# A change to a kernel

A Trainium2 kernel in raw Bass. Each change is traced through the code before it is run; then its result is given, and at the end why.

## The inputs

From the reference program:

~~~python
D_MODEL = 2048
BATCH = 1
SEQ = 256
DEPTH = 1
HG_HEADS = 8
HG_KDIM = 128
HG_VDIM = 128
HG_QF = HG_HEADS * HG_KDIM
HG_WIDTH = HG_HEADS * HG_VDIM
HG_CHUNK = 64
AT_HEADS = 16
AT_KV_HEADS = 2
AT_HEAD_DIM = 64
AT_GROUP = AT_HEADS // AT_KV_HEADS
AT_WIDTH = AT_HEADS * AT_HEAD_DIM
AT_KV_WIDTH = AT_KV_HEADS * AT_HEAD_DIM
WINDOW = 128
BLOCK = 128
D_FF = 4 * D_MODEL
EPS = 1e-6
SPLIT_SIZES = (HG_QF, HG_QF, HG_WIDTH, HG_WIDTH, AT_WIDTH, AT_KV_WIDTH, AT_KV_WIDTH, D_MODEL, D_MODEL)
D_IN = sum(SPLIT_SIZES)
N_DIFF_HEADS = 8
DIFF_QK_DIM = 64
DIFF_V_DIM = 2 * DIFF_QK_DIM
N_DSA_HEADS = 8
DSA_HEAD_DIM = 128
N_IDX_HEADS = 16
IDX_DIM = 64
INDEX_TOPK = 256
D_FF_2 = ((8 * D_MODEL // 3 + 255) // 256) * 256
ROPE_THETA = 500000.0
ROPE_FRACTION = 4
Q_BLOCK = 128
ADA_CHUNKS = 6
RMS_EPS = 1e-6
DIFF_Q = N_DIFF_HEADS * 2 * DIFF_QK_DIM
DIFF_K = N_DIFF_HEADS * 2 * DIFF_QK_DIM
DIFF_V = N_DIFF_HEADS * DIFF_V_DIM
DSA_Q = N_DSA_HEADS * DSA_HEAD_DIM
IDX_K = IDX_DIM
def setup_inputs(seed=0):
    out = dict(first_inputs(seed))
    for name, value in second_inputs(seed + 1).items():
        if name != "x":
            out[name + "_2"] = value
    return out
def setup_inputs(seed=0):
    import zlib
    import numpy as np
    out = dict(_drawn_inputs(seed))
    spreads = {}
    factors = {'q_norm': 3.48,
     'k_norm': 3.366,
     'sinks': 6.792,
     'g_attn_pre_2': 3.259,
     'g_attn_post_2': 4.676,
     'g_ffn_pre_2': 3.479,
     'g_ffn_post_2': 4.841,
     'lambda_q1_2': 64.0,
     'lambda_k1_2': 200.0,
     'lambda_q2_2': 4.103,
     'g_diff_sub_2': 5.543}
    for name, (base, spread) in spreads.items():
        noise = np.random.default_rng([zlib.crc32(name.encode()), seed]).standard_normal(out[name].shape)
        drawn = base * np.exp(spread * noise) if base else spread * noise
        out[name] = __import__('jax').numpy.asarray(drawn.astype(out[name].dtype))
    for name, factor in factors.items():
        out[name] = (out[name] * factor).astype(out[name].dtype)
    return out
~~~

## The kernel

This version passes the check below. Parts that the changes do not touch are left out, as marked.

~~~python
from contextlib import ExitStack
import numpy as np
import concourse.bass as bass
from concourse import mybir
F32 = mybir.dt.float32
F32R = mybir.dt.float32r
I32 = mybir.dt.int32
ACT = mybir.ActivationFunctionType
ALU = mybir.AluOpType
AX = mybir.AxisListType
P = 128
T = 256
# ... lines 13 to 26 left out
HALF = 1024
KT_PANEL = 4
class Layer:
    def __init__(self, before, steps, wide=None):
# ... lines 31 to 46 left out
WH_SLOTS = 4
# ... lines 48 to 66 left out
ADA_SUMMED = {at_half: m for m, (at_half, _) in enumerate(ADA_SUMS_AT)}
ADA_BEFORE = {L4.panel + 4: 0, LF1.panel + 4: 1, **{LF1.panel + 32 * c + 36: 2 * c + 3 for c in range(4)}}
RAW_SLOTS = 4
PANEL_INC = 64
N_VECTORS = 15
N_SMALL = 10
def build(nc, x, norm_mix, w_in, lb_logits, hg_norm, q_norm, k_norm, sinks, w_hg_out, w_at_out,
          w_out, norm_ffn, w_up, w_down, c_2, positions_2, w_ada_2, b_ada_2, g_attn_pre_2,
          g_attn_post_2, g_ffn_pre_2, g_ffn_post_2, w_in_2, lambda_q1_2, lambda_k1_2, lambda_q2_2,
          lambda_k2_2, g_diff_sub_2, w_o_2, w_gate_2, w_up_2, w_down_2,
          k_ident, k_dup, k_sel, k_spread, k_rot, k_invf, k_alibi, k_causal, k_hmask, k_scan, out):
    xt_spill = nc.dram_tensor("xt_spill", (P, ND * T), F32, kind="Internal").ap()
    row_spill = nc.dram_tensor("row_spill", (2, D), F32, kind="Internal").ap()
    gate_spill = nc.dram_tensor("gate_spill", (8, P, 4 * T), F32, kind="Internal").ap()
    ctx = ExitStack()
    with ctx:
        base = 16512
        def at(name, shape, dt, kb):
            return nc.alloc_sbuf_tensor_at(name, shape, dt, offset=base + int(kb * 1024))
        raw = at("raw", [P, RAW_SLOTS, 2048], F32, 0)
        wh = at("wh", [P, WH_SLOTS, HALF], F32R, 32)
        wl = at("wl", [P, WH_SLOTS, HALF], F32R, 48)
        hs = at("hs", [P, ND, 2 * T], F32R, 64)
        xt = at("xt", [P, ND, T], F32, 96)
        ada_w = at("ada_w", [P, 2, 1024], F32, 112)
        ada_acc = at("ada_acc", [P, 1024], F32, 120)
        z = at("z", [P, 48, T], F32, 124)
        xin = at("xin", [P, 2, D], F32, 124)
        xn = at("xn", [P, 2, D], F32, 140)
        ff = at("ff", [P, 16, 2 * T], F32R, 124)
        ohg = at("ohg", [P, 8, 2 * T], F32R, 124)
        oat = at("oat", [P, 8, 2 * T], F32R, 140)
        te = at("te", [P, 4, T], F32, 172)
        ts = at("ts", [P, 4, T], F32, 176)
        gt = at("gt", [P, 4, T], F32, 180)
        sq_first = at("sq_first", [P, 2, 4, T], F32, 156)
        x_rows = at("x_rows", [P, 2, D], F32, 156)
        a_rows = at("a_rows", [P, 2, D], F32, 96)
        x_back = at("x_back", [P, 2, D], F32, 96)
        mix_rows = at("mix_rows", [P, 2, D], F32, 124)
        f_rows = at("f_rows", [P, 2, D], F32, 124)
        ff_rows = at("ff_rows", [P, 2, D], F32, 156)
        ga_row = at("ga_row", [P, D], F32, 148)
        gf_row = at("gf_row", [P, D], F32, 112)
        unused = at("unused", [P, 2, 512], F32, 180)
        ada_more = at("ada_more", [P, 2, 1024], F32, 184)
        mask = at("mask", [P, SC], F32, 192)
        trig = at("trig", [P, 2, 2, T], F32, 194)
        rot = at("rot", [P, 2, P], F32, 198)
        ident = at("ident", [P, P], F32, 199)
        sel = at("sel", [P, 2, 38], F32, 199.5)
        spread = at("spread", [20, 20 * 64], F32, 181)
        psq = at("psq", [P, 2, 2, T], F32, 188)
        ones = at("ones", [P, P], F32, 200)
        rstd = at("rstd", [P, 2, T], F32, 200.5)
        rows1 = at("rows1", [96, P], F32, 202.5)
        rows2 = at("rows2", [NCOL, P], F32, 203)
        dup = at("dup", [P, 2, P], F32, 202.5)
        cols = at("cols", [P, NCOL + 96], F32, 203.5)
        mod = at("mod", [P, 96], F32, 204.5)
        sm_cols = at("sm_cols", [P, 256], F32, 205)
        lam_in = at("lam_in", [P, 4, 64], F32, 206)
        ada_ring = [ada_w[:, 0, :], ada_w[:, 1, :], ada_more[:, 0, :], ada_more[:, 1, :]]
        bada = cols[:, NCOL:NCOL + 96]
        csil = sm_cols[:, 0:16]
        lbc, omlb = sm_cols[:, 16:24], sm_cols[:, 24:32]
        eps = sm_cols[:, 32:33]
        half_pi = sm_cols[:, 33:34]
        qgain = sm_cols[:, 34:35]
        gdiff = sm_cols[:, 35:36]
        neglam = sm_cols[:, 36:37]
        lamd = sm_cols[:, 38:40]
        lame = sm_cols[:, 40:42]
        invf = sm_cols[:, 42:44]
        sink_b = sm_cols[:, 44:60]
        x_sum, x_root = sm_cols[:, 60:62], sm_cols[:, 62:64]
        a1 = sm_cols[:, 64:80]
        ga = sm_cols[:, 80:96]
        a2 = sm_cols[:, 96:112]
        gf = sm_cols[:, 112:128]
        mx = sm_cols[:, 128:144].rearrange("p (b n) -> p b n", b=2)
        nmx = sm_cols[:, 144:160].rearrange("p (b n) -> p b n", b=2)
        su = sm_cols[:, 160:176].rearrange("p (b n) -> p b n", b=2)
        es = sm_cols[:, 176:192].rearrange("p (b n) -> p b n", b=2)
        rs = sm_cols[:, 192:208].rearrange("p (b n) -> p b n", b=2)
        mx4, nmx4, su4, es4, rs4 = (sm_cols[:, c:c + 16].rearrange("p (b n) -> p b n", b=4)
                                    for c in (128, 144, 160, 176, 192))
        row_sq = [sm_cols[:, 128 + 8 * i:136 + 8 * i] for i in range(4)]
        row_sum = [sm_cols[:, 160 + 2 * i:162 + 2 * i] for i in range(4)]
        row_root = [sm_cols[:, 168 + 2 * i:170 + 2 * i] for i in range(4)]
        m8 = sm_cols[:, 208:224].rearrange("p (b n) -> p b n", b=2)
        iw = sm_cols[:, 224:256].rearrange("p (b n) -> p b n", b=2)
        cum = at("cum", [P, 8, T], F32, 96)
        ea = at("ea", [P, 4, T], F32, 104)
        eb = at("eb", [P, 4, T], F32, 108)
        ec = at("ec", [P, 4, T], F32, 112)
        ed = at("ed", [P, 4, T], F32, 116)
        hmask = at("hmask", [P, T], I32, 120)
        scan1 = at("scan1", [P, T], F32, 121)
        dl = at("dl", [P, 4, 4], F32, 122)
        tok = at("tok", [P, 2, 4, P], F32, 172)
        att = at("att", [P, 2, T], F32, 176)
        st = at("st", [P, 2, 3, P], F32, 178)
        smw1 = at("smw1", [P, 4, 2, SC], F32, 96)
        gs = at("gs", [P, 4, T], F32, 168)
# ... lines 172 to 183 left out
        ps = ctx.enter_context(nc.psum_tensor("ps", [P, 8, 512], F32))
        sems = {}
        def sem(name):
            if name not in sems:
                sems[name] = ctx.enter_context(nc.semaphore(name))
            return sems[name]
# ... lines 190 to 203 left out
        def _(sp):
            slots = raw[:].rearrange("p s (k n) -> p s k n", k=KT_PANEL)
            def load(p, slot, parts):
                sp.wait_ge(wl_ready, 2 * p + 2)
                for n, (c0, width, src) in enumerate(parts):
                    inc = 16 if n < len(parts) - 1 else PANEL_INC - 16 * n
                    sp.dma_start(slots[:, slot, :, c0:c0 + width], src).then_inc(raw_loaded[slot], inc)
# ... lines 211 to 250 left out
            for s in range(11):
                for k in range(4):
                    w = ks(win2, k)
                    c0 = {0: 4352, 1: 4864}.get(s, (3072, 3584, 0, 512, 1024, 1536, 2048, 2560)[s - 3])
                    load(L7.panel + 4 * s + k, k, [(0, 512, w[:, :, c0:c0 + 512])] if s != 2 else
# ... lines 256 to 290 left out
        R_A, R_MIXED, R_F, R_FF = range(4)
        MIXED_EARLY = (range(0, 4), range(4, 8), range(8, 11), range(11, 14))
        FILL_MIX, FILL_MIXED, FILL_FFN, FILL_A, FILL_ATT, FILL_F = range(6)
        pair_norms = ([(Z_AQ + 2 * j, 0, 2 * j, qgain) for j in range(4)]
                      + [(Z_AK, 0, 8, feat(C_KN))] + [(Z_HI + 2 * j, 1, 2 * j, feat(C_HG)) for j in range(4)]
                      + [(Z_DV + 2 * j, 1, 2 * j, gdiff) for j in range(4)])
        PN_Q, PN_HG, PN_DIFF = range(0, 4), range(4, 9), range(9, 13)
        PN_SETS = [PN_Q, PN_HG, PN_DIFF]
        ropes = ([(Z_IQ + 2 * j, 2, 0) for j in range(4)] + [(Z_SK, 1, 1), (Z_IK, 1, 0)]
                 + [(Z_SQ + 2 * j, 2, 1) for j in range(4)] + [(2 * j, 2, 0) for j in range(8)])
        ROPE_AT = dict(zip((20, 22, 28, 29, 30, 31, 36, 38, 44, 46, 51, 53, 58, 59, 66, 68, 74, 75), range(18)))
        ROLL_AT = dict(zip((18, 20, 26, 27, 28, 29, 34, 36, 42, 44, 49, 51, 56, 57, 64, 66, 72, 73), range(18)))
        def roll_rows(w):
            n, heads = (8, (0, 64)) if w == 0 else (16, (0,))
            return [(h + a, h + n - a, n) for h in heads for a in (0, n)]
        def half(m):
            return slice(64 * (m % 2), 64 * (m % 2) + 64)
        def vsems(name):
            return {s: sem(f"{name}_{s}") for s in (
                "scored", "masked", "peaked", "maxed", "expd", "weighted", "turned", "pt_ready", "mixed", "out_hi")}
        SWA = vsems("swa")
        UNITS = range(8)
        GATE_HALVES = 64
        def unit_heads(u):
            return u // 2, (2 * (u % 2), 2 * (u % 2) + 1)
        DIFF, DSA = vsems("diff"), vsems("dsa")
        DSA_UNITS = {60 + 3 * u: u for u in range(4)}
        DIFF_UNITS = {76 + 2 * u: u for u in range(8)}
        SECOND_HALVES = 88
        def narrow_tile(i, n):
            if i < 8:
                return (Z_SQ, Z_SQ + 4, Z_DQ, Z_DQ + 4, Z_DK, Z_DK + 4, Z_DV, Z_DV + 4)[i] + n
            return 4 * (i - 8) + n
        def bank(t, n):
            return 4 * (t % 2) + n
        @block.tensor
        def _(pe):
            def step(p, dp, t, dt, tiles, rhs, panels=4, split=None, after={}):
                pe.wait_ge(tile_summed, 4 * (t + dt) + 4)
                last = len(tiles) - 1
                for h in range(2 * panels):
                    slot = (2 * p + h) % WH_SLOTS
                    if split is not None:
                        pe.wait_ge(split[0], split[1] + 2 * h + 2)
                    pe.wait_ge(wl_ready, 2 * (p + dp) + h + 9)
                    for n, (c0, m) in enumerate(tiles):
                        b = bank(t, n)
                        if h == 0 and n == 3 and p + dp in ADA_BEFORE:
                            pe.wait_ge(ada_read, ADA_BEFORE[p + dp] + 1)
                        for kk in range(2):
                            k = 2 * h + kk
                            end = k == 4 * panels - 1
                            x2 = rhs(n, k)
                            w0 = 512 * kk + c0
                            nc.tensor.matmul(ps[0:m, b, :], wh[:, slot, w0:w0 + m], x2, start=k == 0, stop=False)
                            mm = nc.tensor.matmul(ps[0:m, b, 0:T], wl[:, slot, w0:w0 + m], x2[:, 0:T],
                                                  start=False, stop=end)
                        if h == 2 * panels - 1 and n < last:
                            mm.then_inc(tile_done, 1 if n < last - 1 else 4 - last)
                    mm.then_inc(half_used, 1)
                    if 2 * (p + dp) + h in ADA_SUMMED:
                        ada_sums(ADA_SUMMED[2 * (p + dp) + h])
                    if h in after:
                        after[h]()
            def across(a, p, panels, b, lhs, split=None, after={}):
                last = 2 * panels - 1
                for h in range(2 * panels):
                    slot = (2 * p + h) % WH_SLOTS
                    if split is not None:
                        pe.wait_ge(split[0], split[1] + 2 * h + 2)
                    pe.wait_ge(wl_ready, 2 * p + h + 9)
                    for i in range(2):
                        sums = ps[:, b + i, :]
                        for kk in range(2):
                            k = 2 * h + kk
                            hi, lo = lhs(k, i * P), lhs(k, T + i * P)
                            w = slice(512 * kk, 512 * kk + 512)
                            nc.tensor.matmul(sums, hi, wh[:, slot, w], start=k == 0, stop=False)
                            nc.tensor.matmul(sums, hi, wl[:, slot, w], start=False, stop=False)
                            mm = nc.tensor.matmul(sums, lo, wh[:, slot, w], start=False, stop=k == 2 * last + 1)
                        if h == last and i == 0:
                            mm.then_inc(across_done, 1)
                    mm.then_inc(half_used, 1)
                    if 2 * p + h in ADA_SUMMED:
                        ada_sums(ADA_SUMMED[2 * p + h])
                    if h in after:
                        after[h]()
            def ada_sums(chunk):
                if chunk < 2:
                    pe.wait_ge(tile_summed, 4 * ((L4.step, LF1.step)[chunk] + 1) + 4)
                elif chunk >= 10:
                    pe.wait_ge(tile_summed, 4 * (LF2.step + 8 * (chunk - 9)) + 8)
                elif chunk % 2 == 0:
                    pe.wait_ge(tile_summed, 4 * (LF1.step + 2 * chunk) + 8)
                elif chunk < 9:
                    pe.wait_ge(across_summed, 4 * (chunk - 1))
                else:
                    pe.wait_ge(sem("hs_value"), ND)
                pe.wait_ge(ada_used, 16 * chunk + 20)
                b = ADA_SUMS_AT[chunk][1]
                for j in range(8):
                    mm = nc.tensor.matmul(ps[:, b, j:j + 1], ada_acc[:, j * P:(j + 1) * P], ones[:, 0:1],
                                          start=True, stop=True)
                mm.then_inc(ada_summed, 1)
            FULL = [(0, P), (P, P), (2 * P, P), (3 * P, P)]
            def from_hs(n, k):
                return hs[:, k, :]
            def ff_part(k, c0):
                return ff[:, k, c0:c0 + P]
            def ffn_sums():
                pe.wait_ge(tile_summed, 4 * (LF1.step + 1) + 4)
                pe.wait_ge(sem("squares_folded"), 2)
                for j in range(2):
                    if j:
                        pe.wait_ge(sem("squared"), 4)
                    for i in range(4):
                        mm = nc.tensor.matmul(ps[:, bank(LF1.step + 1, 0), 0:T], ones[:], sq_first[:, j, i, :],
                                              start=(j == 0 and i == 0), stop=(j == 1 and i == 3))
                mm.then_inc(sem("norm_summed"), 1)
            def rows_turn(f, j):
                src, b = (a_rows, f_rows)[f], 4 * f + j % 4
                pe.wait_ge(sem("rows_normed"), 8 * f + j // 2 * 2 + 2)
                if j >= 4:
                    pe.wait_ge(sem("hs_value"), ND * f + 2 * (j - 4) + 2)
                for a in range(2):
                    for i in range(2):
                        mm = nc.tensor.transpose(ps[:, b, a * T + i * P:a * T + (i + 1) * P],
                                                 src[:, i, (2 * j + a) * P:(2 * j + a + 1) * P], ident[:])
                mm.then_inc(sem("rows_turned"), 1)
            def turn_after(f, j):
                return lambda: rows_turn(f, j)
            def pair_sums(ns, b, part=None):
                for n in part or ns:
                    _, kind, row, _ = pair_norms[n]
                    pe.wait_ge(sem("pair_squared"), n + 1)
                    for a in range(2):
                        c = 18 - 2 * (row + a)
                        mm = nc.tensor.matmul(ps[0:20, b, 0:T], sel[:, kind, c:c + 20], psq[:, n % 2, a, :],
                                              start=(n == ns[0] and a == 0), stop=(n == ns[-1] and a == 1))
                    mm.then_inc(sem("pair_summed"), 1)
            def pair_spreads(ns, banks, part=None):
                pe.wait_ge(sem("set_inverted"), PN_SETS.index(ns) + 1)
                for i, n in enumerate(ns):
                    if part is not None and n not in part:
                        continue
                    if i >= len(banks):
                        pe.wait_ge(sem("pair_normed"), n - len(banks) + 1)
                    for a in range(2):
                        c = P * (pair_norms[n][2] + a)
                        mm = nc.tensor.matmul(ps[:, banks[i % len(banks)], a * T:(a + 1) * T],
                                              spread[:, c:c + P], rstd[0:20, 1, :], start=True, stop=True)
                    mm.then_inc(sem("pair_spread"), 1)
            def x_turns(src, t, b):
                for j in range(2):
                    mm = nc.tensor.transpose(ps[:, b, j * T + t * P:j * T + (t + 1) * P],
                                             src[:, t, (2 * b + j) * P:(2 * b + j + 1) * P], ident[:])
                return mm
            pe.wait_ge(sem("ident_loaded"), 16)
            for t in range(2):
                pe.wait_ge(x_loaded[t], 16)
                for b in range(7):
                    mm = x_turns(xin, t, b)
                    if t:
                        mm.then_inc(sem("x_turned"), 1)
            pe.wait_ge(vectors_loaded, 16 * N_VECTORS)
            nc.tensor.transpose(ps[:, 7, 0:96], rows1[:], ident[0:96, 0:96])
            nc.tensor.transpose(ps[:, 7, P:P + NCOL], rows2[:], ident[0:NCOL, 0:NCOL]
                                ).then_inc(sem("vectors_turned"), 1)
            pe.wait_ge(sem("cols_ready"), 2)
            for t in range(2):
                mm = x_turns(xin, t, 7)
            mm.then_inc(sem("x_turned"), 1)
            pe.wait_ge(sem("x_normed"), 2)
            for b in range(8):
                if b < 4:
                    pe.wait_ge(sem("xt_ready"), b + 1)
                else:
                    pe.wait_ge(sem("xt_ready_act"), b - 3)
                for t in range(2):
                    mm = x_turns(xn, t, b)
                mm.then_inc(sem("xn_turned"), 1)
            pe.wait_ge(sem("hs_lo"), 8)
            for s in range(2):
                if s:
                    pe.wait_ge(sem("hs_lo"), ND)
                step(4 * s, 0, s, 0, FULL, from_hs, split=(sem("hs_lo"), 0) if s == 0 else None)
            for i in range(1, 3):
                for s in range(2):
                    step(4 * s, 8 * i, s, 2 * i, FULL, from_hs)
            for s in range(6, 10):
                step(4 * s, 0, s, 0, FULL, from_hs)
            def query_sums():
                pe.wait_ge(tile_summed, 4 * 11 + 4)
                pair_sums(PN_Q, 4)
            step(40, 0, 10, 0, FULL[:2], from_hs, after={3: query_sums})
            def hg_turn(h):
                e = h % 4
                pe.wait_ge(sem("hg_prepared"), 4 * h + 4)
                if h == 0:
                    pe.wait_ge(sem("pair_normed"), 4)
                else:
                    pe.wait_ge(sem("hg_tok"), h)
# ... lines 493 to 600 left out
            def gate_step(s):
                p = LG.panel + 4 * s
                for h in range(8):
                    slot = (2 * p + h) % WH_SLOTS
                    pe.wait_ge(wl_ready, 2 * p + h + 9)
                    for n, (c0, m) in enumerate(FULL):
# ... lines 607 to 610 left out
                        for kk in range(2):
                            k = 2 * h + kk
                            w0 = 512 * kk + c0
                            sums = ps[:, n, 0:T]
                            nc.tensor.matmul(sums, wh[:, slot, w0:w0 + m], hs[:, k, 0:T], start=k == 0, stop=False)
                            nc.tensor.matmul(sums, wl[:, slot, w0:w0 + m], hs[:, k, 0:T], start=False, stop=False)
                            mm = nc.tensor.matmul(sums, wh[:, slot, w0:w0 + m], hs[:, k, T:2 * T], start=False,
# ... lines 618 to 627 left out
            for s in range(8):
                if s == 1:
                    pe.wait_ge(sem("gate_copied"), 32)
                step(LY.panel + 2 * s, 0, LY.step + s, 0, FULL, from_heads, panels=2)
# ... lines 632 to 794 left out
            def narrow_step(i):
# ... lines 796 to 798 left out
                for h in range(8):
                    slot = (2 * p + h) % WH_SLOTS
                    pe.wait_ge(wl_ready, 2 * p + h + 9)
                    for n, (c0, m) in enumerate(FULL):
                        if h == 0 and i:
                            pe.wait_ge(sem("proj_copied"), 4 * i - 3 + n)
                        for kk in range(2):
                            k = 2 * h + kk
                            w0 = 512 * kk + c0
                            sums = ps[:, n, 0:T]
                            nc.tensor.matmul(sums, wh[:, slot, w0:w0 + m], hs[:, k, 0:T], start=k == 0, stop=False)
                            nc.tensor.matmul(sums, wl[:, slot, w0:w0 + m], hs[:, k, 0:T], start=False, stop=False)
                            mm = nc.tensor.matmul(sums, wh[:, slot, w0:w0 + m], hs[:, k, T:2 * T], start=False,
# ... lines 812 to 818 left out
            def dsa_part(k, c0):
                return hs[:, k, c0:c0 + P]
            def diff_part(k, c0):
                return hs[:, 8 + k, c0:c0 + P]
# ... lines 823 to 842 left out
            for c in range(3):
                up = LF2.panel + 48 * c
                t = LF2.step + 8 * c
                steps, panels = (8, 4) if c < 2 else (6, 3)
# ... lines 847 to 858 left out
                for d in range(4):
# ... lines 860 to 863 left out
                    across(24 + 4 * c + d, up + 4 * steps + panels * d, panels, 2 * d, ff_part,
                           split=(ff2_lo, 16 * c) if d == 0 else None)
        @block.scalar
        def _(act):
            def feed(h, dp):
                if h >= N_HALVES:
                    return
                slot, q = (h // 2) % RAW_SLOTS, h % 2
                if q == 0:
                    act.wait_ge(raw_loaded[slot], PANEL_INC * (h // 8 + 1) + PANEL_INC // 4 * dp)
                act.wait_ge(half_used, h + 2 * dp + 1)
                nc.scalar.activation(wh[:, h % WH_SLOTS, :], raw[:, slot, HALF * q:HALF * (q + 1)], ACT.Copy
# ... lines 876 to 902 left out
            def ffn_root():
                act.wait_ge(sem("norm_summed"), 1)
                nc.scalar.activation(rstd[:, 0, :], ps[:, bank(LF1.step + 1, 0), 0:T], ACT.Sqrt, bias=eps,
# ... lines 906 to 954 left out
            def pair_roots(ns, b):
# ... lines 956 to 958 left out
                nc.scalar.activation(rstd[0:20, 1, :], ps[0:20, b, 0:T], ACT.Sqrt, bias=eps[0:20, :],
# ... lines 960 to 1001 left out
            small(sel[:], k_sel)
# ... lines 1003 to 1048 left out
            for s in range(6, 11):
                halves = 8
                for h in range(halves):
# ... lines 1052 to 1064 left out
                    if (s, h) == (10, 1):
                        act.wait_ge(sem("trig_made"), 6)
                        act.dma_start(spread[:], k_spread).then_inc(sem("spread_loaded"), 16)
# ... lines 1068 to 1278 left out
            def heads_of_second(n):
# ... lines 1280 to 1313 left out
                if n == 86:
                    act.wait_ge(sem("rope_sin"), 18)
                    act.dma_start(spread[:], k_spread).then_inc(sem("spread_loaded"), 16)
# ... lines 1317 to 1424 left out
        def _(dve):
            chain = [0]
            def link(ins):
                chain[0] += 1
                ins.then_inc(sem("dve_chain"), 1)
                dve.wait_ge(sem("dve_chain"), chain[0])
                return ins
            def feed(h, dp):
                if h >= N_HALVES:
                    return
                slot, q = (h // 2) % RAW_SLOTS, h % 2
                dve.wait_ge(wh_ready, h + 2 * dp + 1)
                nc.vector.tensor_tensor(wl[:, h % WH_SLOTS, :], raw[:, slot, HALF * q:HALF * (q + 1)],
                                        wh[:, h % WH_SLOTS, :], ALU.subtract).then_inc(wl_ready, 1)
# ... lines 1439 to 1443 left out
            def ada_add(chunk, k):
# ... lines 1445 to 1448 left out
                else:
                    dve.wait_ge(ada_used, 16 * chunk + k + 4)
                    ins = nc.vector.scalar_tensor_tensor(out=ada_acc[:], in0=ada_ring[k % 4], scalar=csil[:, k:k + 1],
# ... lines 1452 to 1469 left out
            def ffn_low(tiles):
                for j in tiles:
                    dve.wait_ge(sem("hs_hi"), ND * FILL_FFN + j + 1)
                    nc.vector.scalar_tensor_tensor(out=hs[:, j, T:2 * T], in0=xt[:, j, :],
                                                   scalar=cols[:, C_NFFN + j:C_NFFN + j + 1], in1=hs[:, j, 0:T],
                                                   op0=ALU.mult, op1=ALU.subtract).then_inc(sem("hs_lo"), 1)
# ... lines 1476 to 1485 left out
            def hs_low(fill, j):
                for k in (2 * j, 2 * j + 1):
                    dve.wait_ge(sem("hs_hi"), ND * fill + k + 1)
                    nc.vector.tensor_tensor(hs[:, k, T:2 * T], ts[:, k % 4, :], hs[:, k, 0:T], ALU.subtract
# ... lines 1490 to 1494 left out
                    else:
                        dve.wait_ge(half_used, 2 * p_end + 4)
                    c = slice(512 * d, 512 * d + 512)
                    nc.vector.tensor_tensor(dst[:, r, c], src[:, r, c], ps[:, b + r, :], ALU.add
                                            ).then_inc(across_summed, 1)
            def rows_gain(i, y, row, d, r):
                dve.wait_ge(sem("row_squared"), 8 * i + 2 * d + r + 1)
                c = slice(512 * d, 512 * d + 512)
                nc.vector.tensor_tensor(y[:, r, c], y[:, r, c], row[:, c], ALU.mult).then_inc(sem("row_gained"), 1)
            def rows_root(i):
                dve.wait_ge(sem("row_squared"), 8 * i + 8)
                nc.vector.tensor_reduce(row_sum[i], row_sq[i].rearrange("p (r d) -> p r d", r=2), AX.X, ALU.add
                                        ).then_inc(sem("row_reduced"), 1)
                dve.wait_ge(sem("row_rooted"), i + 1)
                link(nc.vector.reciprocal(row_root[i], row_root[i]))
            FILLS = [(R_A, x_rows, a_rows, a1, mod[:, 0:ND], FILL_A), (R_F, x_back, f_rows, a2, mod[:, 48:48 + ND], FILL_F)]
            def rows_normed(f, q):
                i, src, dst, _, _, _ = FILLS[f]
                c = slice(512 * q, 512 * q + 512)
                for r in range(2):
                    nc.vector.tensor_scalar(dst[:, r, c], src[:, r, c], row_root[i][:, r:r + 1], None, ALU.mult
                                            ).then_inc(sem("rows_normed"), 1)
            def rows_value(f, j):
                _, _, _, gain, shift, fill = FILLS[f]
                dve.wait_ge(sem("rows_turned"), 8 * f + j + 9)
                for k in (2 * j, 2 * j + 1):
                    if k >= 4:
                        dve.wait_ge(sem("hs_lo"), ND * fill + k - 3)
                    nc.vector.tensor_scalar(ts[:, k % 4, :], ps[:, 4 * f + j % 4, (k % 2) * T:(k % 2 + 1) * T],
                                            gain[:, k:k + 1], shift[:, k:k + 1], ALU.mult, ALU.add
                                            ).then_inc(sem("hs_value"), 1)
            def rows_fill(f):
                fill = FILLS[f][5]
                rows_normed(f, 0)
                rows_normed(f, 1)
                rows_value(f, 0)
                rows_value(f, 1)
                hs_low(fill, 0)
                rows_normed(f, 2)
                rows_value(f, 2)
                hs_low(fill, 1)
                rows_normed(f, 3)
                rows_value(f, 3)
                hs_low(fill, 2)
            def rows_fill_on(f, h):
                if h < 4:
                    rows_value(f, 4 + h)
                if h < 5:
                    hs_low(FILLS[f][5], 3 + h)
            def pair_invert(ns):
                dve.wait_ge(sem("set_rooted"), PN_SETS.index(ns) + 1)
                nc.vector.reciprocal(rstd[0:20, 1, :], rstd[0:20, 1, :]).then_inc(sem("set_inverted"), 1)
            def pair_scale(ns, banks, part=None):
                for i, n in enumerate(ns):
                    if part is not None and n not in part:
                        continue
                    t0, _, _, gain = pair_norms[n]
                    dve.wait_ge(sem("pair_spread"), n + 1)
                    nc.vector.scalar_tensor_tensor(out=z[:, t0:t0 + 2, :], in0=z[:, t0:t0 + 2, :], scalar=gain,
                                                   in1=ps[:, banks[i % len(banks)], :].rearrange(
                                                       "p (a t) -> p a t", a=2),
                                                   op0=ALU.mult, op1=ALU.mult).then_inc(sem("pair_normed"), 1)
            nc.vector.memset(ones[:], 1.0).then_inc(sem("consts_set"), 1)
            nc.vector.memset(eps, EPS).then_inc(sem("consts_set"), 1)
            nc.vector.memset(half_pi, float(np.pi / 2)).then_inc(sem("consts_set"), 1)
            nc.vector.memset(m8[:, 0, 0:2], 0.0).then_inc(wl_ready, 2 * RAW_SLOTS)
            nc.vector.memset(m8[:, 0, 2:4], 0.0).then_inc(half_used, WH_SLOTS)
            nc.vector.memset(m8[:, 0, 4:6], 0.0).then_inc(tile_summed, 8)
            nc.vector.memset(m8[:, 0, 6:8], 0.0).then_inc(ada_used, 4)
            nc.vector.memset(m8[:, 1, 0:2], 0.0).then_inc(ada_summed, 1)
            dve.wait_ge(sem("x_rooted"), 1)
            link(nc.vector.reciprocal(x_root, x_root))
            for t in range(2):
                nc.vector.tensor_scalar(xn[:, t, :], xin[:, t, :], x_root[:, t:t + 1], None, ALU.mult
                                        ).then_inc(sem("x_normed"), 1)
            for b in range(4):
                dve.wait_ge(sem("x_turned"), b + 1)
                nc.vector.tensor_copy(xt[:, 2 * b:2 * b + 2, :], ps[:, b, :].rearrange("p (a t) -> p a t", a=2)
                                      ).then_inc(sem("xt_ready"), 1)
            for h in range(4):
                feed(h, 0)
            for j in range(ND):
                dve.wait_ge(sem("hs_hi"), j // 2 * 2 + 2)
                nc.vector.scalar_tensor_tensor(out=hs[:, j, T:2 * T], in0=ps[:, j // 2, (j % 2) * T:(j % 2 + 1) * T],
                                               scalar=cols[:, C_NMIX + j:C_NMIX + j + 1], in1=hs[:, j, 0:T],
                                               op0=ALU.mult, op1=ALU.subtract).then_inc(sem("hs_lo"), 1)
            lam_init = 0.8 - 0.6 * float(np.exp(-0.3 * 0))
            def setup_first():
                dve.wait_ge(small_loaded, 16 * N_SMALL)
                link(nc.vector.tensor_tensor(lbc, cols[:, C_LB:C_LB + 8], cols[:, C_LB:C_LB + 8], ALU.subtract))
                link(nc.vector.tensor_tensor(lam_in[:, 0, :], lam_in[:, 0, :], lam_in[:, 1, :], ALU.mult))
                link(nc.vector.tensor_tensor(lam_in[:, 1, :], lam_in[:, 2, :], lam_in[:, 3, :], ALU.mult))
                link(nc.vector.tensor_reduce(lamd, lam_in[:, 0:2, :], AX.X, ALU.add))
                link(nc.vector.tensor_scalar(gdiff, feat(C_GD), 1.0 - lam_init, None, ALU.mult))
                nc.vector.tensor_scalar(qgain, feat(C_QN), 0.125, None, ALU.mult).then_inc(sem("setup_values"), 1)
            def setup_second():
                dve.wait_ge(sem("setup_funcs"), 3)
                link(nc.vector.reciprocal(omlb, lbc))
                link(nc.vector.tensor_tensor(lbc, lbc, omlb, ALU.mult))
                link(nc.vector.tensor_tensor(lbc, lbc, lbc, ALU.subtract))
                link(nc.vector.tensor_scalar(omlb, lbc, -1.0, 1.0, ALU.mult, ALU.add))
                link(nc.vector.tensor_tensor(neglam, lame[:, 1:2], lame[:, 0:1], ALU.subtract))
                link(nc.vector.tensor_scalar(neglam, neglam, -lam_init, None, ALU.add))
            two_pi = 2 * np.pi
            parts = []
            rest = two_pi
            for bits in (9, 11, 24):
                e = 2.0 ** (np.floor(np.log2(rest)) - bits + 1)
                parts.append(float(np.float32(np.floor(rest / e) * e)))
                rest -= parts[-1]
            magic = 1.5 * 2.0 ** 23
            def angles(w):
                if w:
                    dve.wait_ge(sem("angle_ready"), 1)
                link(nc.vector.tensor_copy(ang[:], posi[:]))
                link(nc.vector.tensor_scalar(ang[:], ang[:], invf[:, w:w + 1], None, ALU.mult))
                link(nc.vector.tensor_scalar(rnd[:], ang[:], float(1 / two_pi), magic, ALU.mult, ALU.add))
                link(nc.vector.tensor_scalar(rnd[:], rnd[:], -magic, None, ALU.add))
                for c in parts:
                    link(nc.vector.scalar_tensor_tensor(out=ang[:], in0=rnd[:], scalar=-c, in1=ang[:],
# ... lines 1615 to 1642 left out
            def hg_shift(lo, n):
                b = slice(lo % 4, lo % 4 + n)
                cb = chunked(cum[:, lo:lo + n, :])
                for dst, at_ in ((ea, 31), (ed, 63)):
                    nc.vector.tensor_tensor(chunked(dst[:, b, :]), cb,
                                            cb[:, :, at_:at_ + 1].to_broadcast([P, 4 * n, 64]),
                                            ALU.subtract).then_inc(sem("hg_shifted"), 1)
# ... lines 1650 to 1697 left out
            def hg_advance(h):
                dve.wait_ge(sem("hg_kv"), 2 * h + 2)
                for c in range(3):
# ... lines 1701 to 1703 left out
                    else:
                        dve.wait_ge(sem("hg_state"), 3 * h + c)
                        ins = nc.vector.scalar_tensor_tensor(
# ... lines 1707 to 1712 left out
            def swa_mask(u):
# ... lines 1714 to 1717 left out
                for j, m in enumerate(heads):
                    dve.wait_ge(SWA["scored"], 2 * u + j + 1)
                    slope = float(np.float32(2.0) ** np.float32(-8.0 * (4 * g + m + 1) / 16))
# ... lines 1721 to 1730 left out
                link(nc.vector.tensor_tensor(m3, m3, sk, ALU.max))
                link(nc.vector.tensor_tensor(e3, sk, m3, ALU.subtract))
                nc.vector.tensor_scalar(nmx4[:, b, :], mx4[:, b, :], -1.0, None, ALU.mult).then_inc(SWA["maxed"], 1)
            def swa_weigh(u):
                b = u % 4
                dve.wait_ge(SWA["expd"], 5 * (u + 1))
                link(nc.vector.tensor_tensor(su4[:, b, :], su4[:, b, :], es4[:, b, :], ALU.add))
                link(nc.vector.reciprocal(rs4[:, b, :], su4[:, b, :]))
# ... lines 1739 to 1744 left out
            def swa_low(u):
                dve.wait_ge(SWA["out_hi"], u + 1)
                nc.vector.tensor_tensor(oat[:, u, T:2 * T], ps[:, 6, 0:T], oat[:, u, 0:T], ALU.subtract
                                        ).then_inc(sem("swa_out_lo"), 1)
            def hg_low(tiles):
                for h in tiles:
                    dve.wait_ge(sem("ohg_hi"), h + 1)
                    nc.vector.tensor_tensor(ohg[:, h, T:2 * T], z[:, Z_HI + h, :], ohg[:, h, 0:T], ALU.subtract
# ... lines 1753 to 1813 left out
            def mixed_low(tiles):
                for j in tiles:
                    dve.wait_ge(sem("hs_hi"), ND * FILL_MIXED + j + 1)
                    nc.vector.tensor_tensor(hs[:, j, T:2 * T], z[:, Z_MIX + j, :], hs[:, j, 0:T], ALU.subtract
# ... lines 1818 to 1830 left out
            def ffn_up(c):
                for s in range(4):
                    p, t = LF1.panel + 4 * s, LF1.step + 4 * c + s
                    u = 4 * s
                    for h in range(8):
                        feed(2 * p + h + 4, 32 * c)
                        if (c, s, h) == (0, 0, 6):
                            dve.wait_ge(sem("rooted"), 1)
                            link(nc.vector.reciprocal(rstd[:, 0, :], rstd[:, 0, :]))
                    for n in range(4):
                        total(t, 0, n, ts[:, n, :])
                    for n in range(4):
                        summed(t, 0, n)
                        nc.vector.tensor_tensor(ts[:, n, :], ts[:, n, :], rstd[:, 0, :], ALU.mult
# ... lines 1845 to 1850 left out
                    for n in range(4):
                        dve.wait_ge(sem("ff_hi"), 16 * c + u + n + 1)
                        nc.vector.tensor_tensor(ff[:, u + n, T:2 * T], ts[:, n, :], ff[:, u + n, 0:T],
                                                ALU.subtract).then_inc(sem("ff_lo"), 1)
# ... lines 1855 to 1865 left out
            def modulate(dst, m0, c0, one):
                link(nc.vector.scalar_tensor_tensor(out=dst, in0=mod[:, m0:m0 + ND], scalar=one,
                                                    in1=cols[:, c0:c0 + ND], op0=ALU.add, op1=ALU.mult))
# ... lines 1869 to 1912 left out
            def select():
                dve.wait_ge(picked, TOPK // 2)
                link(nc.vector.tensor_scalar(sc[:], sc[:], TAKEN / 1.5, -NEG, ALU.is_le, ALU.mult))
                link(nc.vector.scalar_tensor_tensor(out=selm[:], in0=sc[:], scalar=NEG, in1=mask[:],
# ... lines 1917 to 1930 left out
            def dsa_weigh(u):
                b = u % 4
                dve.wait_ge(DSA["expd"], 4 * (u + 1))
                link(nc.vector.reciprocal(rs4[:, b, :], su4[:, b, :]))
# ... lines 1935 to 1945 left out
            def diff_weigh(u):
                b = u % 4
                dve.wait_ge(DIFF["expd"], 4 * (u + 1))
                link(nc.vector.reciprocal(rs4[:, b, :], su4[:, b, :]))
                link(nc.vector.tensor_scalar(rs4[:, b, 2:4], rs4[:, b, 2:4], neglam, None, ALU.mult))
# ... lines 1951 to 1959 left out
            def attention_low(tiles):
                for j in tiles:
                    dve.wait_ge(sem("hs_hi"), ND * FILL_ATT + j + 1)
                    src = z[:, (Z_SQ if j < 8 else Z_DV - 8) + j, :]
                    nc.vector.tensor_tensor(hs[:, j, T:2 * T], src, hs[:, j, 0:T], ALU.subtract
                                            ).then_inc(sem("hs_lo"), 1)
            def heads_of_second(n):
# ... lines 1967 to 1974 left out
                if n == 32:
# ... lines 1976 to 1979 left out
                    link(nc.vector.tensor_copy(sc[:], mask[:]))
# ... lines 1981 to 2044 left out
            def gated(p, t, u):
# ... lines 2046 to 2056 left out
                for n in range(2):
                    dve.wait_ge(sem("ff2_hi"), u[0] + u[1] + n + 1)
                    nc.vector.tensor_tensor(ff[:, u[1] + n, T:2 * T], ts[:, 2 + n, :], ff[:, u[1] + n, 0:T],
                                            ALU.subtract).then_inc(sem("ff2_lo"), 1)
# ... lines 2061 to 2072 left out
                        dve.wait_ge(across_copied, 8 + 2 * d + 2)
                        rows_add(28 + d, p + 4, 2 * d, ff_rows, ff_rows, d)
            for s in range(6):
                gated(LF2.panel + 96 + 4 * s, LF2.step + 16 + s, (32, 2 * s))
            for d in range(4):
                p = LF2.panel + 120 + 3 * d
                for h in range(6):
                    feed(2 * p + h + 4, 0)
                    if d and h == 2:
                        if d == 1:
                            dve.wait_ge(sem("row_loaded"), 32)
                        for r in range(2):
                            rows_gain(R_FF, ff_rows, gf_row, d - 1, r)
                rows_add(32 + d, p + 3, 2 * d, ff_rows, ff_rows, d)
            rows_gain(R_FF, ff_rows, gf_row, 3, 0)
            rows_root(R_FF)
            rows_gain(R_FF, ff_rows, gf_row, 3, 1)
            for d in range(4):
                c = slice(512 * d, 512 * d + 512)
                dve.wait_ge(sem("row_gained"), 8 + 2 * d + 2)
                for r in range(2):
                    nc.vector.scalar_tensor_tensor(out=x_back[:, r, c], in0=ff_rows[:, r, c],
                                                   scalar=row_root[R_FF][:, r:r + 1], in1=x_back[:, r, c],
                                                   op0=ALU.mult, op1=ALU.add).then_inc(sem("row_updated"), 1)
    return nc
def constants():
    f32 = np.float32
    p = np.arange(P)
    rot = np.zeros((P, 2, P), f32)
    invf = np.zeros((P, 2), f32)
    for w, width in enumerate((64, 128)):
        n = width // 4
        freq = np.float32(500000.0) ** (-(np.arange(0, n, 2, dtype=f32) / f32(n)))
        for m in range(P):
            d = m % width
            if d < n // 2:
                rot[m + n // 2, w, m] = 1.0
            elif d < n:
                rot[m - n // 2, w, m] = 1.0
            if d < n:
                invf[m, w] = freq[d % (n // 2)] * (-1.0 if d < n // 2 else 1.0)
    dist = np.concatenate([(qt * P + p)[:, None] - np.arange(KEYS[qt])[None, :] for qt in range(2)], axis=1)
    causal = np.where(dist >= 0, 0.0, NEG).astype(f32)
    alibi = np.where((dist >= 0) & (dist < 128), dist, 3e30).astype(f32)
    sel = np.zeros((P, 2, 38), f32)
    sel[:64, 0, 18] = sel[64:, 0, 19] = 1.0
    sel[:, 1, 18:20] = 0.5
    s, c = p[:, None], (np.arange(T) % P)[None, :]
    return dict(
        k_ident=np.eye(P, dtype=f32),
        k_dup=np.stack([(p[:, None] == 64 * h + p[None, :] % 64) for h in range(2)], axis=1).astype(f32),
        k_sel=sel, k_spread=(np.arange(20)[:, None] == np.arange(20 * 64)[None, :] // 64).astype(f32),
        k_rot=rot, k_invf=invf, k_alibi=alibi, k_causal=causal,
        k_hmask=((s <= c) & (s // 64 == c // 64)).astype(np.int32),
        k_scan=np.broadcast_to((np.arange(T) % 64 != 0).astype(f32), (P, T)).copy(),
    )
_INS = ["x", "norm_mix", "w_in", "lb_logits", "hg_norm", "q_norm", "k_norm", "sinks", "w_hg_out",
        "w_at_out", "w_out", "norm_ffn", "w_up", "w_down", "c_2", "positions_2", "w_ada_2", "b_ada_2",
        "g_attn_pre_2", "g_attn_post_2", "g_ffn_pre_2", "g_ffn_post_2", "w_in_2", "lambda_q1_2",
        "lambda_k1_2", "lambda_q2_2", "lambda_k2_2", "g_diff_sub_2", "w_o_2", "w_gate_2", "w_up_2",
        "w_down_2"]
def kernel(**inputs):
    import concourse.bacc as bacc
    from concourse.bass_utils import run_bass_kernel_spmd
    nc = bacc.Bacc("TRN2", target_bir_lowering=False, num_devices=1)
    data = {n: np.ascontiguousarray(inputs[n]) for n in _INS}
    data.update(constants())
    aps = [nc.dram_tensor(n, a.shape, mybir.dt.from_np(a.dtype), kind="ExternalInput").ap()
           for n, a in data.items()]
    out = nc.dram_tensor("out", (1, T, D), F32, kind="ExternalOutput").ap()
    build(nc, *aps, out)
    r = run_bass_kernel_spmd(nc, [data], core_ids=[0])
    return r.results[0]["out"]
~~~

## The check

Each version is built for the chip and then run in the instruction-level simulator with its race detector on. The run must end, and the outputs must be finite and agree with the reference within bounds. A version can fail by a data race, a semaphore race, a deadlock, NaN or inf, wrong values, a read of memory that it has not written, or a refusal by the build. The simulator fills memory that was never written with NaN and refuses most reads of bytes that still belong to an earlier tile.

## Change 1, to the kernel above

~~~diff
--- before.py
+++ after.py
@@ -115,10 +115,12 @@
         rot = at("rot", [P, 2, P], F32, 198)
         ident = at("ident", [P, P], F32, 199)
         sel = at("sel", [P, 2, 38], F32, 199.5)
-        spread = at("spread", [20, 20 * 64], F32, 181)
+        spread = at("spread", [52, 20 * 64], F32, 181)
+        spread_r = at("spread_r", [52, 20 * 64], F32R, 181)
         psq = at("psq", [P, 2, 2, T], F32, 188)
         ones = at("ones", [P, P], F32, 200)
         rstd = at("rstd", [P, 2, T], F32, 200.5)
+        factors = at("factors", [P, T], F32R, 200.5)
         rows1 = at("rows1", [96, P], F32, 202.5)
         rows2 = at("rows2", [NCOL, P], F32, 203)
         dup = at("dup", [P, 2, P], F32, 202.5)
@@ -438,7 +440,7 @@
                     for a in range(2):
                         c = P * (pair_norms[n][2] + a)
                         mm = nc.tensor.matmul(ps[:, banks[i % len(banks)], a * T:(a + 1) * T],
-                                              spread[:, c:c + P], rstd[0:20, 1, :], start=True, stop=True)
+                                              spread_r[:, c:c + P], factors[0:52, :], start=True, stop=True)
                     mm.then_inc(sem("pair_spread"), 1)
             def x_turns(src, t, b):
                 for j in range(2):
@@ -1543,7 +1545,10 @@
                     hs_low(FILLS[f][5], 3 + h)
             def pair_invert(ns):
                 dve.wait_ge(sem("set_rooted"), PN_SETS.index(ns) + 1)
-                nc.vector.reciprocal(rstd[0:20, 1, :], rstd[0:20, 1, :]).then_inc(sem("set_inverted"), 1)
+                link(nc.vector.reciprocal(rstd[0:20, 1, :], rstd[0:20, 1, :]))
+                link(nc.vector.tensor_copy(factors[0:20, :], rstd[0:20, 1, :]))
+                nc.vector.tensor_tensor(factors[32:52, :], rstd[0:20, 1, :], factors[0:20, :], ALU.subtract
+                                        ).then_inc(sem("set_inverted"), 1)
             def pair_scale(ns, banks, part=None):
                 for i, n in enumerate(ns):
                     if part is not None and n not in part:
@@ -1555,6 +1560,7 @@
                                                        "p (a t) -> p a t", a=2),
                                                    op0=ALU.mult, op1=ALU.mult).then_inc(sem("pair_normed"), 1)
             nc.vector.memset(ones[:], 1.0).then_inc(sem("consts_set"), 1)
+            link(nc.vector.memset(rstd[:, 0, :], 0.0))
             nc.vector.memset(eps, EPS).then_inc(sem("consts_set"), 1)
             nc.vector.memset(half_pi, float(np.pi / 2)).then_inc(sem("consts_set"), 1)
             nc.vector.memset(m8[:, 0, 0:2], 0.0).then_inc(wl_ready, 2 * RAW_SLOTS)
@@ -2121,7 +2127,7 @@
     return dict(
         k_ident=np.eye(P, dtype=f32),
         k_dup=np.stack([(p[:, None] == 64 * h + p[None, :] % 64) for h in range(2)], axis=1).astype(f32),
-        k_sel=sel, k_spread=(np.arange(20)[:, None] == np.arange(20 * 64)[None, :] // 64).astype(f32),
+        k_sel=sel, k_spread=((np.arange(52)[:, None] % 32) == np.arange(20 * 64)[None, :] // 64).astype(f32),
         k_rot=rot, k_invf=invf, k_alibi=alibi, k_causal=causal,
         k_hmask=((s <= c) & (s // 64 == c // 64)).astype(np.int32),
         k_scan=np.broadcast_to((np.arange(T) % 64 != 0).astype(f32), (P, T)).copy(),
~~~

### Trace

1. The diff, hunk by hunk.
 - Allocations: `spread` grows from 20 to 52 partitions at 181 KiB, 5120 bytes per partition. `spread_r` names the same bytes as F32R. `factors` [P, 256] F32R sits at 200.5 KiB, which is `rstd[:, 0, :]`.
 - `pair_spreads`: the matmul takes `spread_r[:, c:c + P]` and `factors[0:52, :]`.
 - `pair_invert`: reciprocal, copy, subtract; `set_inverted` moves to the subtract.
 - Start of VectorE: a linked memset of `rstd[:, 0, :]`.
 - `constants`: `k_spread` becomes [52, 1280] with a row modulo of 32.

2. The bytes of `spread`. It covers 181 to 186 KiB, as before, now on partitions 0 to 51. Printed neighbours there are `gt` and `unused` (180 to 184) and `ada_more` (184 to 192), all declared with 128 partitions. Could rows 20 to 51 have a user that rows 0 to 19 lacked? The first load is behind `act.wait_ge(sem("trig_made"), 6)` and the second behind `act.wait_ge(sem("rope_sin"), 18)`. `ropes` has 8 + 10 = 18 entries (4, 2, 4, 8), so the second wait covers all of them. Both waits cover whole instructions rather than rows. Lines 172 to 183, which allocate more buffers, are left out. Among the printed tensors no access is confined to rows 20 to 51.

3. The DMA. `act.dma_start(spread[:], k_spread)` now has 52 × 1280 on both sides, F32 to F32, so there is no cast on this HWDGE queue. That explains the alias: the Trainium skill's DMA page ties a cast to GpSimd issue and says a float32r destination always casts. Loading under the F32 name avoids this. The engine count is the largest divisor of 52 up to 16, which is 13, and the sequencer writes the other 3, so the semaphore still rises by 16. The wait on `spread_loaded` is in left-out lines; neither the load's increment nor its place in the ACT stream changes.

4. The values in `k_spread`. Row r is 1 where r % 32 equals column // 64, which runs 0 to 19. Row 0 selects columns 0 to 63, as does row 32. Row 19 and row 51 select 1216 to 1279. Rows 20 to 31 have r % 32 of 20 to 31 and match nothing, so they are all zero. The product is therefore factors[j] + factors[32 + j] for feature block j. With factors[j] the rounded reciprocal and factors[32 + j] the remainder, the sum restores the fp32 value closely. The weights 0 and 1 are exact in F32R.

5. Rows 20 to 31 of `factors`. Zero weight times NaN would still be NaN, so who writes those rows? The new `link(nc.vector.memset(rstd[:, 0, :], 0.0))` covers all 128 partitions before anything else. Later `ffn_root` writes `rstd[:, 0, :]`, again across 128 partitions, with Sqrt of a mean square plus eps, and the DVE reciprocal in `ffn_up` keeps it finite. So in sets `PN_Q` and `PN_HG` these rows are 0, and in `PN_DIFF` they are finite leftovers times 0. No NaN source here.

6. Does `rstd[:, 0, :]` have a life that `factors` cuts into? Printed users are `ffn_root` (ACT write), the reciprocal at (c, s, h) = (0, 0, 6), and the `ffn_up` multiplies. `PN_Q` and `PN_HG` act on Z_AQ, Z_AK and Z_HI of the first layer, ahead of its feed-forward. `PN_DIFF` acts on Z_DV of the second layer, past it. The live range of the feed-forward factor thus holds no `pair_invert`. Left-out lines could hold another user; none is printed.

7. Order at the first hand-over, `PN_HG` to `ffn_root`. ACT waits `norm_summed`, incremented by a PE matmul issued after the `PN_HG` spreads. The Trainium skill's TensorE page says matmuls start and complete in program order, so the spreads have read `factors` when ACT writes. VectorE's writes precede them through `set_inverted`. The hand-over is covered.

8. The second hand-over, `ffn_up` to `PN_DIFF`. The readers of `rstd[:, 0, :]` are on VectorE. Their results feed `ff_hi`, on which VectorE itself waits (`16 * c + u + n + 1`), long before the third `pair_invert`. The link between the multiplies and `ff_hi` lies in lines 1845 to 1850, left out. The later linked instructions on VectorE also put semaphore waits between.

9. Inside `pair_invert`, with same-engine hazards in mind: the skill's VectorE page warns that back-to-back instructions do not make a read-after-write safe. Reciprocal is linked (increment and wait on `dve_chain`), the copy is linked, and the subtract carries `set_inverted` to 1, 2, 3. Every read follows a completed write. `chain[0]` is counted in Python, so the additional links shift all later targets consistently. The memset sits between two `consts_set` increments and leaves that count alone.

10. Re-use by the next set. Can set 2's copy overwrite `factors` while set 1's spreads read it? `pair_scale` waits `pair_spread` at n + 1 for each member on VectorE, the writer; `PN_Q` ends at 4, `PN_HG` at 9. Parts may split the calls over left-out places, but `pair_spreads` of a set needs that set's own inversion, and overwriting early would already have been ACT's race on `rstd[0:20, 1, :]`. ACT's next square root must follow the old spreads' reads; those follow `set_inverted`, hence VectorE's new reads of row 1. That order got longer, not looser.

11. Operand legality. The subtract reads two SBUF inputs both starting at partition 0 and writes from 32, 20 rows in one quadrant; the page's hang condition concerns inputs in different quadrants, so it does not arise. F32R as output and as `in1` matches `wl` and `hs_low`. The matmul has K = 52 from partition 0 on both operands, both F32R, 128 weight columns, 256 moving columns, fp32 output within one bank. Each a uses start and stop, with no open group in the bank.

12. Written under another name. `spread_r` is never written as such; its bytes come by the DMA into `spread`, and rows 20 to 31 of `factors` come through F32 `rstd`. The bytes themselves are written before the first read. Whether a builder check demands an F32R-typed producer is something the Trainium skill does not say, and no printed line shows such a check. It remains the main open risk.

13. Weighing. No race, hang or wrong value was found on the printed lines. The riskiest access is the PE read of `factors[0:52, :]`, whose unwritten rows 20 to 31 are closed by `link(nc.vector.memset(rstd[:, 0, :], 0.0))`. The forecast is a pass, with a refusal over the aliased F32R operand as the likeliest alternative.

Verdict before the run: it passes the check (chance of passing: 77 in 100).

### Result

The version read memory that it had not written, or went out of bounds.

~~~text
RuntimeError: Attempt to read data for sbuf tensor spread_r_82 (id: 39) accessed memory that's potentially conflicting with
  - spread_81 (line 85, 
~~~

## Trying a fix

The message, cut after `(line 85, `, refuses a read of `spread_r_82` because its bytes conflict with `spread_81`. Both names start at 181 KiB. ACT loads `spread[:]`, nothing writes `spread_r`, and PE reads `spread_r[:, c:c + P]`: the added alias and matmul operands set the fault off. Step 12 saw the two names but counted the bytes as written. Rows 20 to 31 of `factors` repeat the slip: only `rstd[:, 0, :]` is written there, by the memset and later by `ffn_root` and the reciprocal in `ffn_up`. A repair can add a write under each name that PE reads, after each load and before `set_inverted`. `pair_invert` serves both: an in-place copy after `spread_loaded` reaches 16 or 32, and zeros into `factors[0:32, :]`. An F32R DMA destination would instead be a cast, which HWDGE lacks.

~~~diff
--- before.py
+++ after.py
@@ -1546,4 +1546,10 @@
             def pair_invert(ns):
                 dve.wait_ge(sem("set_rooted"), PN_SETS.index(ns) + 1)
+                turn = PN_SETS.index(ns)
+                if turn != 1:
+                    dve.wait_ge(sem("spread_loaded"), 16 * (turn // 2 + 1))
+                    link(nc.vector.tensor_copy(spread_r[:], spread[:]))
+                for a in range(2):
+                    link(nc.vector.tensor_scalar(factors[0:32, a * P:(a + 1) * P], ones[0:32, :], 0.0, None, ALU.mult))
                 link(nc.vector.reciprocal(rstd[0:20, 1, :], rstd[0:20, 1, :]))
                 link(nc.vector.tensor_copy(factors[0:20, :], rstd[0:20, 1, :]))
~~~

Both PE operands are now written under the names PE reads, and linked waits put those writes before `set_inverted`. The copy covers exactly the bytes it reads, and 0 and 1 stay exact. New risks are the VectorE wait on `spread_loaded`, which needs each load issued before ACT's matching square root, a left-out read of `spread` under its F32 name, and a left-out overlap on the added rows. The first is likely satisfied, so a pass is favoured. Chance of passing: 77 in 100.

The patched version passed the check.

The pass confirms that both operands are accepted once VectorE writes them under the names PE reads; the patched version was not run on a chip. The zeroing of `factors[0:32, :]` was not tested alone, so no run shows that refusal. The F32R pair stays, at the price of VectorE waits on the two loads. With that zeroing, `link(nc.vector.memset(rstd[:, 0, :], 0.0))` has no printed use left. The try's "needs each load issued before ACT's matching square root" is too strict: the wait needs only that ACT can issue each load without waiting for that inversion, and where the roots stand in ACT's stream is left out.

## Why change 1 failed

The deciding rule stands in the check: most reads of bytes that still belong to an earlier tile are refused, and this matmul read was. Address and finite contents do not count. Before the change the printed loads and reads used `spread` alone, and the factors were written and read as `rstd`.

A chip keeps no owner for bytes. The same 4-byte words, all 0 or 1, would sit at that address, so for this pair only the checker objects (not run on a chip). The in-place copy rewrites the same 0 and 1, and in rows 20 to 31 of `factors` the zeros replace only finite values that meet zero weights, so the patch computes the same result and only quiets the check.

The trace in hindsight. Step 12 stood on the exact place: "`spread_r` is never written as such; its bytes come by the DMA into `spread`". It then let the point go because the bytes are written before the first read, and turned the doubt into a builder check on F32R producers. The text of the check already decides it.

Step 3 is right that loading under the F32 name avoids the DMA cast, but it did not ask for a write under the second name afterwards, which the patched version supplies. Step 5 finds no NaN in rows 20 to 31 of `factors`, yet it asked only about values: the memset through `rstd[:, 0, :]` leaves those bytes with `rstd`. Step 13 closed its riskiest access by that line, and expected trouble from the alias only as a refusal of the operand.

To carry over. When a change gives one SBUF range a second tensor name, check for each read that the last write of every byte read went through that same name, since this simulator tracks ownership by tensor and not by value.
